# Layer-0 start-up: four staging buffers for the memory-weight pieces, a reordered load queue, and the bias-row widening split per head

A Trainium2 kernel in raw Bass, reviewed for correctness before it was run.

## The reference

~~~python
import jax, jax.numpy as jnp
from jax import lax
import numpy as np
D_MODEL = 1024
BATCH = 1
SEQ = 2048
DEPTH = 2
DEC_BATCH = 8
DEC_SEQ = 16
PAST_LEN = 128
CHUNK = 64
N_PAST_CHUNKS = 8
PAST_BAND = N_PAST_CHUNKS * CHUNK
BAND = (N_PAST_CHUNKS + 1) * CHUNK
MIX_WIDTH = 3 * D_MODEL // 4
X_WIDTH = D_MODEL // 4
D_INNER = MIX_WIDTH + X_WIDTH
HD_A = 64
H_A = MIX_WIDTH // HD_A
REL_CLIP = 128
DK_B = 128
DV_B = 128
H_B = MIX_WIDTH // DK_B
H_X = 4
HD_X = X_WIDTH // H_X
N_MEM = 256
N_MIXERS = 2
N_A = (DEPTH + 1) // 2
N_B = DEPTH // 2
D_PROJ = 3 * MIX_WIDTH + X_WIDTH + D_INNER
EPS = 1e-6
NEG = -1e30
F32 = jnp.float32
kernel_name = 'hybrid_streaming_encoder_step'
def rmsnorm(x, g):
    x32 = x.astype(F32)
    y = x32 * lax.rsqrt(jnp.mean(x32 * x32, axis=-1, keepdims=True) + EPS)
    return (y * g.astype(F32)).astype(x.dtype)
def heads(t, h, d):
    return t.reshape(*t.shape[:-1], h, d)
def rel_bias_lookup(table, dist):
    idx = jnp.clip(dist, -REL_CLIP, REL_CLIP) + REL_CLIP
    return table[:, idx].astype(F32)
def band_attn_prompt(q, k, v, table):
    b, t = q.shape[:2]
    nc = t // CHUNK
    qc = q.reshape(b, nc, CHUNK, H_A, HD_A)
    pad = ((0, 0), (N_PAST_CHUNKS, 0), (0, 0), (0, 0), (0, 0))
    kp = jnp.pad(k.reshape(b, nc, CHUNK, H_A, HD_A), pad)
    vp = jnp.pad(v.reshape(b, nc, CHUNK, H_A, HD_A), pad)
    kb = jnp.concatenate([kp[:, j:j + nc] for j in range(N_PAST_CHUNKS + 1)], axis=2)
    vb = jnp.concatenate([vp[:, j:j + nc] for j in range(N_PAST_CHUNKS + 1)], axis=2)
    s = jnp.einsum('bcqhd,bckhd->bchqk', qc, kb).astype(F32) * (HD_A ** -0.5)
    dist = PAST_BAND + jnp.arange(CHUNK)[:, None] - jnp.arange(BAND)[None, :]
    s = s + rel_bias_lookup(table, dist)
    valid = (jnp.arange(BAND) // CHUNK)[None, :] >= (N_PAST_CHUNKS - jnp.arange(nc))[:, None]
    s = jnp.where(valid[None, :, None, None, :], s, NEG)
    p = jax.nn.softmax(s, axis=-1).astype(v.dtype)
    o = jnp.einsum('bchqk,bckhd->bcqhd', p, vb)
    return o.reshape(b, t, MIX_WIDTH)
def band_attn_sample(q, k, v, k_cache, v_cache, table):
    b, s_len = q.shape[:2]
    L = k_cache.shape[1]
    kk = jnp.concatenate([k_cache.astype(k.dtype), k], axis=1)
    vv = jnp.concatenate([v_cache.astype(v.dtype), v], axis=1)
    s = jnp.einsum('bqhd,bkhd->bhqk', q, kk).astype(F32) * (HD_A ** -0.5)
    dist = L + jnp.arange(s_len)[:, None] - jnp.arange(L + s_len)[None, :]
    s = s + rel_bias_lookup(table, dist)
    p = jax.nn.softmax(s, axis=-1).astype(v.dtype)
    o = jnp.einsum('bhqk,bkhd->bqhd', p, vv)
    return o.reshape(b, s_len, MIX_WIDTH)
def hgrn2_inputs(a, b, c, lb):
    q = heads(a, H_B, DK_B).astype(F32)
    z = heads(b, H_B, DK_B).astype(F32)
    i = heads(c, H_B, DV_B).astype(F32)
    lbh = lb.reshape(H_B, DK_B)
    log_f = jnp.logaddexp(jnp.log(lbh), jnp.log1p(-lbh) + jax.nn.log_sigmoid(z))
    k = (1.0 - lbh) * jax.nn.sigmoid(-z)
    return q, k, i, log_f
def hgrn2_block(S, q, k, i, log_f):
    t = q.shape[1]
    A = jnp.cumsum(log_f, axis=1)
    causal = jnp.tril(jnp.ones((t, t), dtype=bool))
    diff = A[:, :, None] - A[:, None, :]
    decay = jnp.exp(jnp.where(causal[None, :, :, None, None], diff, -jnp.inf))
    attn = jnp.einsum('bthk,btshk,bshk->bhts', q, decay, k)
    o = jnp.einsum('bhts,bshv->bthv', attn, i) + jnp.einsum('bthk,bhkv->bthv', q * jnp.exp(A), S)
    a_last = A[:, -1]
    S_new = jnp.exp(a_last)[..., None] * S + jnp.einsum('bshk,bshv->bhkv', k * jnp.exp(a_last[:, None] - A), i)
    return S_new, o
def hgrn2_prompt(q, k, i, log_f):
    b, t = q.shape[:2]
    nb = t // CHUNK
    def to_blocks(u):
        return u.reshape(b, nb, CHUNK, *u.shape[2:]).swapaxes(0, 1)
    S0 = jnp.zeros((b, H_B, DK_B, DV_B), F32)
    S, o = lax.scan(lambda S, xs: hgrn2_block(S, *xs), S0,
                    (to_blocks(q), to_blocks(k), to_blocks(i), to_blocks(log_f)))
    return S, o.swapaxes(0, 1).reshape(b, t, H_B, DV_B)
def hgrn2_out(o, g, dtype):
    o = rmsnorm(o, g.reshape(H_B, DV_B))
    return o.reshape(*o.shape[:-2], MIX_WIDTH).astype(dtype)
def mem_kv(mem, g, w):
    kv = rmsnorm(mem, g) @ w
    return heads(kv[..., :X_WIDTH], H_X, HD_X), heads(kv[..., X_WIDTH:], H_X, HD_X)
def cross_attn(q, mk, mv):
    s = jnp.einsum('bthd,bmhd->bhtm', q, mk.astype(q.dtype)).astype(F32) * (HD_X ** -0.5)
    p = jax.nn.softmax(s, axis=-1).astype(q.dtype)
    o = jnp.einsum('bhtm,bmhd->bthd', p, mv.astype(q.dtype))
    return o.reshape(*o.shape[:-2], X_WIDTH)
def in_proj(x, g, w):
    p = rmsnorm(x, g) @ w
    m = MIX_WIDTH
    return (p[..., :m], p[..., m:2 * m], p[..., 2 * m:3 * m],
            heads(p[..., 3 * m:3 * m + X_WIDTH], H_X, HD_X), p[..., 3 * m + X_WIDTH:])
def out_proj(x, mix_o, xq, mk, mv, gate, w):
    y = jnp.concatenate([mix_o, cross_attn(xq, mk, mv)], axis=-1) * jax.nn.silu(gate)
    return x + y @ w
def setup_inputs(seed: int = 0) -> dict:
    key = jax.random.key(seed)
    ks = jax.random.split(key, 18)
    band_len = min(PAST_BAND, PAST_LEN)
    def nrm(k, shape, s=1.0):
        return s * jax.random.normal(k, shape, F32)
    return {
        'x_prompt': nrm(ks[0], (BATCH, SEQ, D_MODEL)),
        'x_sample': nrm(ks[1], (DEC_BATCH, DEC_SEQ, D_MODEL)),
        'cache_a_k': nrm(ks[2], (N_A, DEC_BATCH, band_len, H_A, HD_A)),
        'cache_a_v': nrm(ks[3], (N_A, DEC_BATCH, band_len, H_A, HD_A)),
        'state_b': nrm(ks[4], (N_B, DEC_BATCH, H_B, DK_B, DV_B), 0.3),
        'cache_mem_k': nrm(ks[5], (DEPTH, DEC_BATCH, N_MEM, H_X, HD_X)),
        'cache_mem_v': nrm(ks[6], (DEPTH, DEC_BATCH, N_MEM, H_X, HD_X)),
        'mem_prompt': nrm(ks[7], (BATCH, N_MEM, D_MODEL)),
        'ln_g': 1.0 + nrm(ks[8], (DEPTH, D_MODEL), 0.02),
        'w_in': nrm(ks[9], (DEPTH, D_MODEL, D_PROJ), D_MODEL ** -0.5),
        'w_out': nrm(ks[10], (DEPTH, D_INNER, D_MODEL), D_INNER ** -0.5),
        'rel_bias_table': nrm(ks[11], (N_A, H_A, 2 * REL_CLIP + 1), 0.5),
        'lower_bounds': nrm(ks[12], (N_B, MIX_WIDTH)),
        'hgrn_norm_g': 1.0 + nrm(ks[13], (N_B, MIX_WIDTH), 0.02),
        'mem_norm_g': 1.0 + nrm(ks[14], (DEPTH, D_MODEL), 0.02),
        'w_mem_kv': nrm(ks[15], (DEPTH, D_MODEL, 2 * X_WIDTH), D_MODEL ** -0.5),
        'final_g': 1.0 + nrm(ks[16], (D_MODEL,), 0.02),
    }
def reference(x_prompt, x_sample, cache_a_k, cache_a_v, state_b, cache_mem_k, cache_mem_v, mem_prompt,
              ln_g, w_in, w_out, rel_bias_table, lower_bounds, hgrn_norm_g, mem_norm_g, w_mem_kv, final_g):
    lb_all = jnp.cumsum(jax.nn.softmax(lower_bounds.astype(F32), axis=0), axis=0)
    lb_all = lb_all - lb_all[:1]
    xp, xs = x_prompt, x_sample
    ak_p, av_p, sb_p, mk_pl, mv_pl, ak_s, av_s, sb_s = [], [], [], [], [], [], [], []
    for l in range(DEPTH):
        j = l // N_MIXERS
        mk_p, mv_p = mem_kv(mem_prompt, mem_norm_g[l], w_mem_kv[l])
        a_p, b_p, c_p, xq_p, g_p = in_proj(xp, ln_g[l], w_in[l])
        a_s, b_s, c_s, xq_s, g_s = in_proj(xs, ln_g[l], w_in[l])
        if l % N_MIXERS == 0:
            k_p, v_p = heads(b_p, H_A, HD_A), heads(c_p, H_A, HD_A)
            o_p = band_attn_prompt(heads(a_p, H_A, HD_A), k_p, v_p, rel_bias_table[j])
            k_s, v_s = heads(b_s, H_A, HD_A), heads(c_s, H_A, HD_A)
            o_s = band_attn_sample(heads(a_s, H_A, HD_A), k_s, v_s, cache_a_k[j], cache_a_v[j], rel_bias_table[j])
            keep = min(PAST_BAND, k_p.shape[1])
            ak_p.append(k_p[:, -keep:])
            av_p.append(v_p[:, -keep:])
            ak_s.append(k_s)
            av_s.append(v_s)
        else:
            S_p, o = hgrn2_prompt(*hgrn2_inputs(a_p, b_p, c_p, lb_all[j]))
            o_p = hgrn2_out(o, hgrn_norm_g[j], xp.dtype)
            S_s, o = hgrn2_block(state_b[j].astype(F32), *hgrn2_inputs(a_s, b_s, c_s, lb_all[j]))
            o_s = hgrn2_out(o, hgrn_norm_g[j], xs.dtype)
            sb_p.append(S_p.astype(xp.dtype))
            sb_s.append(S_s.astype(state_b.dtype))
        xp = out_proj(xp, o_p, xq_p, mk_p, mv_p, g_p, w_out[l])
        xs = out_proj(xs, o_s, xq_s, cache_mem_k[l], cache_mem_v[l], g_s, w_out[l])
        mk_pl.append(mk_p)
        mv_pl.append(mv_p)
    y_prompt = rmsnorm(xp, final_g)
    y_sample = rmsnorm(xs, final_g)
    return (y_prompt, y_sample, jnp.stack(ak_p), jnp.stack(av_p), jnp.stack(sb_p), jnp.stack(mk_pl), jnp.stack(mv_pl),
            jnp.stack(ak_s), jnp.stack(av_s), jnp.stack(sb_s))
_drawn_inputs = setup_inputs
def setup_inputs(seed=0):
    import zlib
    import numpy as np
    out = dict(_drawn_inputs(seed))
    spreads = {}
    factors = {'hgrn_norm_g': 6.024, 'mem_norm_g': 2.773, 'final_g': 2.858}
    for name, (base, spread) in spreads.items():
        noise = np.random.default_rng([zlib.crc32(name.encode()), seed]).standard_normal(out[name].shape)
        drawn = base * np.exp(spread * noise) if base else spread * noise
        out[name] = __import__('jax').numpy.asarray(drawn.astype(out[name].dtype))
    for name, factor in factors.items():
        out[name] = (out[name] * factor).astype(out[name].dtype)
    return out
~~~

## The kernel before

This version passed the check below.

Parts that the change does not touch are left out, as marked.

~~~python
from contextlib import ExitStack
import concourse.bass as bass
from concourse import mybir
F32 = mybir.dt.float32
F32R = mybir.dt.float32r
U32 = mybir.dt.uint32
ALU = mybir.AluOpType
ACT = mybir.ActivationFunctionType
AX_X = mybir.AxisListType.X
P = 128
D = 1024
KD = D // P
SEQ = 2048
NT = SEQ // P
TS = NT
NTOK = SEQ + P
SB, SL = 8, 16
MIX = 768
MG = MIX // P
HA, HD = 12, 64
HX = 4
NMEM = 256
XW = HX * HD
NG = (3 * MIX + XW + D) // P
CHUNK = 64
BAND = 640
CLIP = 128
EPS = 1e-6
DEPTH = 2
BIG = 1e30
GQ, GK, GV, GX, GG = 0, MG, 2 * MG, 3 * MG, 3 * MG + 2
HALF, SHALF = 2 * P, P // 2
PASSES, TERMS, WPAIRS = NT // 4, 7, NG // 2
STEPS = TERMS * WPAIRS
ORDER = [0, 1, 2] + list(range(GG // 2, NG // 2)) + list(range(3, GG // 2))
def place(step):
    p, r = divmod(step, STEPS)
    c, j = divmod(r, TERMS)
# ... lines 39 to 42 left out
BLOCKS = [(0, 512), (512, 512), (1024, 384), (1408, 384), (1792, 384)]
NBLK = len(BLOCKS)
def wait(eng, sem, value):
    if not (isinstance(value, int) and value <= 0):
        eng.wait_ge(sem, value)
def counted(eng, value):
    return value if isinstance(value, int) else eng.to_reg(value)
def sweep(eng, first, last, per, body):
    n = (last - first) // per
    for r in range(min(per, last - first)):
# ... lines 53 to 59 left out
class Semaphores:
    def __init__(self, nc, software):
        self.nc, self.held, self.ctx, self._software = nc, [], ExitStack(), software
    def __enter__(self):
        return self
    def __call__(self, name):
        self.held.append(self.ctx.enter_context(self.nc.semaphore(name)))
        return self.held[-1]
    def software(self, name):
        return self._software.enter_context(self.nc.semaphore(name))
# ... lines 70 to 82 left out
class Ahead:
    def __init__(self, sem, name):
        self.sem, self.loads = sem(name), []
    def issue(self, sp):
        for out, src in self.loads:
            sp.dma_start(out, src).then_inc(self.sem, 16)
    def wait(self, eng):
        eng.wait_ge(self.sem, 16 * len(self.loads))
class Keep:
    def __init__(self, sem, sb):
        self.extv = sb("extv", [HA, 768])
        self.kv = sb("kv", [P, 4, 2 * XW])
        self.s_row, self.s_ext, self.s_out = sem("keep_row"), sem("keep_ext"), sem("keep_out")
    def borrow(self, nc):
        with ExitStack() as shadow:
            self.wkv = [shadow.enter_context(nc.sbuf_tensor(f"bg_wkvb{i}", [P, 2, 2 * XW], F32)) for i in range(2)]
            self.sq = shadow.enter_context(nc.sbuf_tensor("bg_sq", [P, D], mybir.dt.bfloat16))
    def widen(self, eng, ext, ext_row):
        eng.wait_ge(self.s_row, 16)
        eng.dma_start(ext, ext_row.unsqueeze(1).to_broadcast([HA, P, 768])).then_inc(self.s_ext, 16)
class Early:
    COUNT, RING = 4, 6
    def __init__(self, sem, sb, w_in, neg_half):
        self.x = sb("np_x4", [P, self.COUNT, D])
        self.first = Ahead(sem, "pj1_first")
        self.first.buf = sb("pj1_wraw", [P, KD, 2 * P])
        self.w_pairs = w_in[1].rearrange("(k p) (c n) -> c p k n", p=P, n=2 * P)
        self.first.loads = [(self.first.buf[:], self.w_pairs[0])]
        self.ss, self.ms, self.rs = (sb(f"np_{n}", [P, NT + 1]) for n in ("ss", "ms", "rs"))
        self.junk = sb("np_junk", [P, D], mybir.dt.bfloat16)
# ... lines 113 to 129 left out
class Sample:
    STEPS = 4
    def __init__(self, sem, sb):
        self.ins = sb("sm_in", [P, 4, MIX])
        self.q, self.f, self.k, self.iT = (self.ins[:, i] for i in range(4))
# ... lines 135 to 158 left out
    def step(self, nc, dve, i):
# ... lines 160 to 169 left out
        nc.vector.tensor_tensor(two(self.km[2 * m], m)[:, :, 0], two(self.km[m], m)[:, :, 0],
                                tot[:, :, 1].to_broadcast([P, n, m]), ALU.mult)
        nc.vector.tensor_tensor(self.tm[2 * m].unsqueeze(2), tot[:, :, 0], tot[:, :, 1], ALU.mult).then_inc(self.s_st, 1)
    def carry(self, nc, act, i):
        m, two = 1 << (i - 1), self.two
# ... lines 175 to 181 left out
class Halves:
    SLOTS = TERMS + 2
    SUMS = {0: ((0, 0), (1, 1), ALU.add), 2: ((1, 0), (0, 0), ALU.subtract), 4: ((0, 1), (1, 1), ALU.subtract),
            5: ((0, 0), (0, 1), ALU.add), 6: ((1, 0), (1, 1), ALU.add)}
    PLAIN = {1: (0, 0), 3: (1, 1)}
    def __init__(self, nc, sem, l, sb, keep):
        self.sum, self.hi, self.lo = {}, {}, {}
        for i in [*range(TERMS, self.SLOTS), *range(TERMS)]:
# ... lines 190 to 193 left out
            with ExitStack() as shadow:
                self.sum[i] = shadow.enter_context(nc.sbuf_tensor(f"x{l}_sum{i}", [P, 4, n], F32))
            self.lo[i] = sb(f"x{l}_lo{i}", [P, 4, n], F32R)
        with ExitStack() as shadow:
            self.raw0 = {(r, h): shadow.enter_context(nc.sbuf_tensor(f"x{l}_raw0{r}{h}", [P, 4, HALF + SHALF], F32))
# ... lines 199 to 213 left out
    MADE = {0: {0: 1, 2: 2, 4: 3, 5: 4, 6: 5}, 1: {0: 1, 6: 2, 2: 3, 5: 4, 4: 5}}
    def add(self, nc, dve, p, j):
        a, b, op = self.SUMS[j]
        raw = self.raw if p else self.raw0
        if p:
            dve.wait_ge(self.s_add, 5 * p + self.MADE[1][j] - 1)
            if j == 5:
                dve.wait_ge(self.s_lo, TERMS * p + 2)
        nc.vector.tensor_tensor(self.source(p, j), raw[a][:], raw[b][:], op).then_inc(self.s_add, 1)
    def high(self, nc, act, p, j):
        if j in self.SUMS:
            act.wait_ge(self.s_add, 5 * p + self.MADE[min(p, 1)][j])
        nc.scalar.copy(self.of(self.hi, p, j), self.source(p, j)).then_inc(self.s_hi, 1)
    def low(self, nc, dve, p, j):
        dve.wait_ge(self.s_hi, TERMS * p + j + 1)
        nc.vector.tensor_tensor(self.of(self.lo, p, j), self.source(p, j), self.of(self.hi, p, j).bitcast(F32),
                                ALU.subtract).then_inc(self.s_lo, 1)
class Terms:
    SUMS = {0: ((0, 0), (1, 1), ALU.add), 1: ((1, 0), (1, 1), ALU.add), 3: ((0, 0), (0, 1), ALU.add),
            5: ((1, 0), (0, 0), ALU.subtract), 6: ((0, 1), (1, 1), ALU.subtract)}
    PLAIN = {2: (1, 1), 4: (0, 0)}
    ON_DVE, ON_POOL = (0, 1, 3), (5, 6)
    def __init__(self, sem, l, sb, sb_in, w_in, tsum):
        self.l, self.tsum = l, tsum
        self.pairs = w_in[l].rearrange("(k p) (c n) -> c p k n", p=P, n=2 * P)
        self.raw = [sb(f"pj{l}_wraw{i}", [P, KD, 2 * P]) for i in range(2)]
        self.hi, self.lo, self.sum = [], [], []
        for j in range(TERMS):
            self.hi.append(sb(f"pj{l}_wh{j}", [P, 4, P], F32R))
            with ExitStack() as shadow:
                self.sum.append(sb_in(shadow)(f"pj{l}_wt{j}", [P, 4, P]))
            self.lo.append(sb(f"pj{l}_wl{j}", [P, 4, P], F32R))
        self.first = [Ahead(sem, f"pj{l}_first{c}") for c in range(2)]
        for c in range(2):
            self.first[c].loads = [(self.raw[c][:], self.pairs[ORDER[c]])]
# ... lines 249 to 255 left out
    def source(self, step):
        p, c, j = place(step)
        return self.raw_of(c, self.PLAIN[j]) if p == 0 and j in self.PLAIN else self.sum[j][:]
    def loaded(self, eng, c):
        if c < 2:
            self.first[c].wait(eng)
        else:
            eng.wait_ge(self.s_w[c % 2], 16 * (c // 2))
    def summed(self, eng, c, j):
        if j in self.ON_DVE:
            eng.wait_ge(self.s_dve, len(self.ON_DVE) * c + self.ON_DVE.index(j) + 1)
        else:
            eng.wait_ge(self.s_pool, len(self.ON_POOL) * c + self.ON_POOL.index(j) + 1)
    def add(self, nc, eng, step):
        _, c, j = place(step)
        a, b, op = self.SUMS[j]
        self.loaded(eng, c)
        wait(eng, self.s_mm, step - TERMS + 1)
        on, done = (nc.vector, self.s_dve) if j in self.ON_DVE else (nc.gpsimd, self.s_pool)
        on.tensor_tensor(self.sum[j][:], self.raw_of(c, a), self.raw_of(c, b), op).then_inc(done, 1)
    def keep(self, sp, step):
        _, c, j = place(step)
        self.summed(sp, c, j)
        sp.dma_start(self.tsum[c, j], self.sum[j][:]).then_inc(self.s_tst[j], 16)
    def fetch(self, sp, step):
        p, c, j = place(step)
# ... lines 282 to 290 left out
    def high(self, nc, act, step):
# ... lines 292 to 299 left out
        nc.scalar.mul(self.hi[j][:], self.source(step), scale_of(c, self.l)).then_inc(self.s_hi, 1)
    def low(self, nc, dve, step):
        p, c, j = place(step)
        dve.wait_ge(self.s_hi, step + 1)
# ... lines 304 to 307 left out
class Chain:
    def __init__(self, eng, sem):
        self.eng, self.sem, self.n = eng, sem, 0
    def __call__(self, ins):
        self.n += 1
        ins.then_inc(self.sem, 1)
        self.eng.wait_ge(self.sem, self.n)
def hybrid_encoder(nc, x_prompt, x_sample, cache_a_k, cache_a_v, state_b, cache_mem_k, cache_mem_v, mem_prompt,
                   ln_g, w_in, w_out, rel_bias_table, lower_bounds, hgrn_norm_g, mem_norm_g, w_mem_kv, final_g,
# ... lines 317 to 319 left out
    with top, nc.allow_non_contiguous_dma(reason="channel vectors onto partitions, and the small bias table"):
        def dram(name, shape):
            return nc.dram_tensor(name, shape, F32, kind="Internal").ap()
        def sb_in(ctx):
            return lambda name, shape, dt=F32: ctx.enter_context(nc.sbuf_tensor(name, shape, dt))
        def sb_far_in(ctx):
            return lambda name, shape, dt=F32: ctx.enter_context(nc.sbuf_tensor(name, shape, dt, side="right"))
        def ps_in(ctx):
            return lambda name, shape, dt=F32: ctx.enter_context(nc.psum_tensor(name, shape, dt))
# ... lines 329 to 347 left out
        xs_t = x_sample.rearrange("b s d -> (b s) d")
        def x_of(t):
            return xs_t if isinstance(t, int) and t == TS else xp_t[t]
        with ExitStack() as ctx:
            with Semaphores(nc, software) as sem:
                sb0 = sb_in(ctx)
                with ExitStack() as shadow:
                    keep = Keep(sem, sb_in(shadow))
                x = Halves(nc, sem, 0, sb0, keep)
                w = Terms(sem, 0, sb0, sb_in, w_in, tsum)
                begin(nc, sem, sb_in, ps_in, locals(), x, w, x_of, keep)
                project(nc, sem, sb_in, ps_in, locals(), x, w, x_of, proj, keep, ext, ext_row)
        with ExitStack() as memory:
            with ExitStack() as outer:
                with Semaphores(nc, software) as sem1:
                    with ExitStack() as shadow:
                        early = Early(sem1, sb_far_in(shadow), w_in, neg_half)
                    with Semaphores(nc, software) as sem:
                        s_stx = prompt_band(nc, 0, sem, sb_in, sb_far_in, ps_in, locals(), early)
# ... lines 367 to 383 left out
                prompt_hgrn(nc, 1, sem, sb_in, ps_in, locals(), o_s, woh, wol)
def begin(nc, sem, sb_in, ps_in, v, x, w, x_of, keep):
    ident, g_ln, g_mem, g_hgrn, lb, lb1 = (v[n] for n in ("ident", "g_ln", "g_mem", "g_hgrn", "lb", "lb1"))
    neg_half, seqmask, mem_kT, mem_v, ext_row = (v[n] for n in ("neg_half", "seqmask", "mem_kT", "mem_v", "ext_row"))
    extv, kv, s_row, s_out = keep.extv, keep.kv, keep.s_row, keep.s_out
    RING, PIECES, PER = 3, 8, 2
    order = [TS, 0, "m0", "m1", 1, 2, 3]
    S_ALL = len(order)
    s_in = [sem(f"bg_in{i}") for i in range(RING)]
    s_wkv = [sem(f"bg_wkv{i}") for i in range(2)]
    s_gall, s_tab, s_const, s_turn, s_cols, s_extv, s_gt = (
        sem(f"bg_{n}") for n in ("gall", "tab", "const", "turn", "cols", "extv", "gt"))
    s_sq, s_ms, s_rs, s_xn, s_tp, s_xT = (sem(f"bg_{n}") for n in ("sq", "ms", "rs", "xn", "tp", "xT"))
    s_piece, s_kvev, s_kt, s_lbx, s_lbe, c_pool, c_dve = (
        sem(f"bg_{n}") for n in ("piece", "kvev", "kt", "lbx", "lbe", "cpool", "cdve"))
    def is_mem(s):
        return isinstance(order[s], str)
    def mem_before(s):
        return sum(is_mem(i) for i in range(s))
    def mem_rows(s):
        return int(order[s][1])
    LAST = S_ALL - 1
# ... lines 406 to 411 left out
    with ExitStack() as ctx:
# ... lines 413 to 420 left out
        TP = [[ps(f"bg_tp{i}{h}", [P, 512]) for h in range(2)] for i in range(2)]
        KV = [ps(f"bg_kv{i}", [P, 512]) for i in range(4)]
        with nc.Block() as block:
            @block.sync
            def _(sp):
                def load(s):
                    if s >= RING:
                        sp.wait_ge(s_tp, 2 * (s - RING) + 2)
                    if is_mem(s):
                        t = mem_rows(s)
                        src = v["mem_prompt"][0, t * P:(t + 1) * P]
                    else:
                        src = x_of(order[s])
                    sp.dma_start(xt[s % RING][:], src).then_inc(s_in[s % RING], 16)
                def piece(j):
                    l, c = divmod(j, PIECES // DEPTH)
                    wait(sp, s_piece, j - 1)
                    rows = slice(c * PER * P, (c + 1) * PER * P)
                    sp.dma_start(wkv[j % 2][:], v["w_mem_kv"][l, rows].rearrange("(k p) n -> p k n", p=P)
                                 ).then_inc(s_wkv[j % 2], 16)
                def outputs(l):
                    for t in range(2):
                        i = 2 * l + t
                        sp.wait_ge(s_kvev, i + 1)
                        for out, cols in ((v["mem_k_prompt"], slice(0, XW)), (v["mem_v_prompt"], slice(XW, 2 * XW))):
                            sp.dma_start(out[l, 0, t * P:(t + 1) * P].rearrange("p h d -> p (h d)"), kv[:, i, cols]
                                         ).then_inc(s_out, 16)
                load(0)
                load(1)
                load(2)
                piece(0)
                load(3)
                piece(1)
                load(4)
                load(5)
                piece(2)
                load(6)
                sp.wait_ge(s_extv, 1)
                sp.dma_start(ext_row, extv[:]).then_inc(s_row, 16)
                piece(3)
                w.first[0].issue(sp)
                for j in range(4, PIECES):
                    piece(j)
                w.first[1].issue(sp)
                for j in (0, 1, 3):
                    w.keep(sp, j)
                outputs(0)
                outputs(1)
            @block.scalar
            def _(act):
                at = 0
                for src, n in ((v["ln_g"], DEPTH * KD), (v["mem_norm_g"], DEPTH * KD), (v["hgrn_norm_g"], MG),
                               (v["lower_bounds"], MG)):
                    act.dma_start(gall[at:at + n], src.rearrange("l (k p) -> (l k) p", p=P)).then_inc(s_gall, 16)
                    at += n
                act.dma_start(tab[:], v["rel_bias_table"][0]).then_inc(s_tab, 16)
# ... lines 477 to 480 left out
                def values(l):
                    act.wait_ge(s_piece, PIECES // DEPTH * (l + 1))
                    for t in range(2):
                        nc.scalar.copy(kv[:, 2 * l + t], KV[2 * l + t][:]).then_inc(s_kvev, 1)
                def keys(l):
                    act.wait_ge(s_kt, l + 1)
# ... lines 487 to 491 left out
                for s in range(S_ALL):
                    if s + 2 < S_ALL:
                        square(s + 2)
                    if s == 3:
                        act.wait_ge(s_lbx, 1)
                        nc.scalar.activation(lbe[:], lbd[:], ACT.Exp).then_inc(s_lbe, 1)
                    if s == LAST:
                        act.wait_ge(x.s_raw, x.evacuated)
                        for j in range(4):
                            x.high(nc, act, 0, j)
                            w.high(nc, act, j)
                            if j == 1:
                                values(0)
                        x.high(nc, act, 0, 4)
                        x.high(nc, act, 0, 5)
                keys(0)
                values(1)
                keys(1)
            @block.gpsimd
            def _(pool):
                link = Chain(pool, c_pool)
# ... lines 513 to 525 left out
            def _(dve):
# ... lines 527 to 550 left out
                for s in range(S_ALL):
# ... lines 552 to 564 left out
                    else:
                        for h in range(2):
# ... lines 567 to 569 left out
                            if order[s] == TS:
                                for i, at in enumerate((0, HALF)):
                                    nc.vector.tensor_tensor(x.raw0[h, i][:, :, at:at + SHALF], turned[:, :, i * SHALF:(i + 1) * SHALF],
                                                            gain.to_broadcast([P, 4, SHALF]), ALU.mult).then_inc(x.s_raw, 1)
                            else:
                                i, at = order[s] // 2, order[s] % 2 * P + (SHALF if order[s] < 2 else 0)
# ... lines 576 to 579 left out
                        link(nc.vector.reciprocal(lbr[:], lbe[:]))
                        link(nc.vector.tensor_tensor(lb[:], lbe[:], lbr[:], ALU.mult))
                        link(nc.vector.tensor_tensor(lb[:], lb[:], lb[:], ALU.subtract))
                        nc.vector.tensor_scalar(lb1[:], lb[:], -1.0, 1.0, ALU.mult, ALU.add)
                dve.wait_ge(x.s_raw, x.evacuated)
                for j in (0, 2, 4, 5):
                    x.add(nc, dve, 0, j)
                for j in w.ON_DVE:
                    w.add(nc, dve, j)
                for j in range(4):
                    x.low(nc, dve, 0, j)
                    w.low(nc, dve, j)
                x.low(nc, dve, 0, 4)
                x.low(nc, dve, 0, 5)
                dve.wait_ge(s_kvev, 2)
                nc.vector.tensor_copy(mem_v[:, 0], kv[:, 0:2, XW:2 * XW])
                dve.wait_ge(s_kvev, 4)
                nc.vector.tensor_copy(mem_v[:, 1], kv[:, 2:4, XW:2 * XW])
            @block.tensor
            def _(pe):
                def tile(s):
                    pe.wait_ge(s_xn, s + 1)
                    if s >= 2:
# ... lines 603 to 608 left out
                                                  xt[s % RING][:, k * P:(k + 1) * P], ident[:])
                        if k % 4 == 3:
                            ins.then_inc(s_tp, 1)
                def product(n):
                    j, r = divmod(n, 4)
                    l, c = divmod(j, PIECES // DEPTH)
                    kk, t = divmod(r, 2)
                    k = c * PER + kk
                    if r == 0:
                        pe.wait_ge(s_wkv[j % 2], 16 * (j // 2 + 1))
                        if j == 0:
                            pe.wait_ge(s_xT, 8)
                    ins = nc.tensor.matmul(KV[2 * l + t][:], xT[l][:, k, t * P:(t + 1) * P], wkv[j % 2][:, kk],
                                           start=(k == 0), stop=(k == KD - 1))
                    if r == 3:
                        ins.then_inc(s_piece, 1)
                def keys(l):
                    for t in range(2):
                        i = 2 * l + t
                        pe.wait_ge(s_kvev, i + 1)
                        for g in range(2):
                            ins = nc.tensor.transpose(KV[i][:, g * P:(g + 1) * P], kv[:, i, g * P:(g + 1) * P], ident[:])
                    ins.then_inc(s_kt, 1)
                pe.wait_ge(c_pool, 2)
                pe.wait_ge(s_gall, 64)
                nc.tensor.transpose(KV[0][:, 0:44], gall[:], ident[0:44, 0:44]).then_inc(s_turn, 1)
                for s in range(S_ALL):
                    tile(s)
# ... lines 637 to 642 left out
def project(nc, sem, sb_in, ps_in, v, x, w, x_of, proj, keep, ext, ext_row):
    l = 0
    ident, g_ln, neg_half = v["ident"], v["g_ln"], v["neg_half"]
    ALL, TILES = PASSES * STEPS, 4 * (PASSES - 1)
# ... lines 647 to 651 left out
    RAWS = x.evacuated
# ... lines 653 to 656 left out
    GATES = [c for c in range(WPAIRS) if kind_of(c) == gate]
# ... lines 658 to 664 left out
    with ExitStack() as ctx:
        sb, ps = sb_in(ctx), ps_in(ctx)
        nat = [sb(f"pj{l}_nat{i}", [P, D]) for i in range(2)]
        WIDE = 2 * (HALF + SHALF)
# ... lines 669 to 674 left out
        TP = ps(f"pj{l}_tp", [P, 512])
        BANK = [B1[:], B52[:, 1], B4[:], B52[:, 0], B3[:], B76[:, 1], B76[:, 0]]
# ... lines 677 to 689 left out
        with nc.Block() as block:
            @block.sync
            def _(sp):
# ... lines 693 to 707 left out
                for t in range(ALL + 2 * TERMS):
# ... lines 709 to 711 left out
                    step = t - 3 + TERMS
                    if t >= 3 and step < STEPS and step % TERMS in w.SUMS:
                        w.keep(sp, step)
                    if t >= 9 and (t - 9) % TERMS == 0 and pair(t - 9) < PASSES * WPAIRS and kind_of(pair(t - 9) % WPAIRS) != gate:
                        store(pair(t - 9))
                    if t >= 13 and (t - 13) % TERMS == 0 and pair(t - 13) < PASSES * WPAIRS and kind_of(pair(t - 13) % WPAIRS) == gate:
                        store(pair(t - 13))
                for i in range(2):
                    sp.wait_ge(s_st[i], stored(PASSES * WPAIRS - 2 + i))
                sp.wait_ge(keep.s_ext, 16)
            @block.gpsimd
            def _(pool):
                def load_raw(c):
                    pool.wait_ge(w.s_dve, len(w.ON_DVE) * (c - 1))
                    pool.wait_ge(w.s_pool, len(w.ON_POOL) * (c - 1))
                    pool.wait_ge(w.s_lo, TERMS * (c - 2) + 5)
                    pool.dma_start(w.raw[c % 2][:], w.pairs[ORDER[c]]).then_inc(w.s_w[c % 2], 16)
                def load_tile(i):
                    wait(pool, s_tp, 2 * (i - 1))
# ... lines 731 to 748 left out
            def _(act):
# ... lines 750 to 775 left out
                        ins = nc.scalar.mul(x.raw[kh, r // 2][:, k, (r % 2) * P:(r % 2 + 1) * P], TP[:, k * P:(k + 1) * P],
                                            g_ln[:, l, 4 * kh + k:4 * kh + k + 1])
                        ins.then_inc(x.s_raw, 1) if k == 3 else None
                w.high(nc, act, 4)
                act.wait_ge(x.s_raw, x.evacuated)
                x.high(nc, act, 0, 6)
                w.high(nc, act, 5)
                w.high(nc, act, 6)
                for t in range(ALL + 2 * TERMS):
                    if place(t) == (2, 2, 0):
                        keep.widen(act, ext, ext_row)
                    if t >= 1 and t - 1 < ALL and (t - 1) % TERMS in (0, 1, 3):
                        copy(t - 1)
                    step = t - 2 + TERMS
                    if t >= 2 and step < STEPS:
                        w.high(nc, act, step)
                    step = t - 3 + TERMS
                    if STEPS <= step < ALL:
                        w.high(nc, act, step)
                    for row, lag in ((1, 8), (0, 9)):
# ... lines 796 to 799 left out
                    if p < PASSES - 1:
# ... lines 801 to 808 left out
                        for at, term in ((2, 2), (3, 3), (4, 4), (5, 5), (6, 6)):
                            if (c, j) == (WPAIRS - 1, at):
                                act.wait_ge(s_mm, STEPS * (p + 1) - TERMS + term - 1)
                                x.high(nc, act, p + 1, term)
            @block.vector
            def _(dve):
# ... lines 815 to 842 left out
                for t in range(ALL + 2 * TERMS):
# ... lines 844 to 859 left out
                    if p < PASSES - 1:
# ... lines 861 to 867 left out
                        for at, term in (((9, 4), 0), ((10, 0), 6), ((10, 5), 2), ((11, 5), 5), ((12, 1), 4)):
                            if (c, j) == at:
                                dve.wait_ge(x.s_raw, RAWS + 8 * (p + 1))
                                if p == 0 and term == 0:
                                    dve.wait_ge(keep.s_out, 128)
                                    dve.wait_ge(keep.s_row, 16)
                                x.add(nc, dve, p + 1, term)
                        for at, term in (((10, 2), 0), ((11, 1), 1)):
# ... lines 876 to 909 left out
def norm_project(nc, sem, sb_in, sb_far_in, ps_in, x_mid, xraw, xh, xl, early, s_stx, ident, g_ln, lb, lb1,
                 proj, kgate, samp, cache_mem_k, cache_mem_v):
    l = 1
    RING, BANKS, EARLY = early.RING, 3, early.COUNT
# ... lines 914 to 919 left out
    TAIL, LASTS = NG - 2, NBLK * (NG - 2)
# ... lines 921 to 923 left out
    HALVES = 2 * (NT + 1)
    PIECES = [(0, 256, False), (256, 256, True)] + [(at, n, True) for at, n in BLOCKS[1:]]
    TURNS = [[(4, 5), (6, 7)], [(8, 9, 10, 11), (12, 13, 14, 15)], [(16, 17, 18), (19, 20, 21)],
# ... lines 927 to 938 left out
    with ExitStack() as ctx:
# ... lines 940 to 953 left out
        TP = [ps(f"np_tp{i}", [P, 512]) for i in range(BANKS)]
        with nc.Block() as block:
# ... lines 956 to 964 left out
            def _(sp):
# ... lines 966 to 987 left out
                def load_sample():
# ... lines 989 to 994 left out
                    for i in range(2):
                        sp.dma_start(samp.raw[:, SB * i:SB * (i + 1)], mk[:, SB * i:SB * (i + 1)]).then_inc(samp.s_lk[i], 16)
                for n in range(2 * NBLK):
                    c, (at, w) = pair_block(n)
# ... lines 999 to 1073 left out
            def _(dve):
# ... lines 1075 to 1078 left out
                def gain(c, p):
                    wait(dve, s_w, (c - p) * 8)
                    wait(dve, s_wl, c)
                    nc.vector.tensor_tensor(wg[:], wraw[:, :, p * P:(p + 1) * P],
                                            g_ln[:, l].unsqueeze(2).to_broadcast([P, KD, P]), ALU.mult).then_inc(s_wg, 1)
                def rest(c, p):
                    dve.wait_ge(s_wh, c + 1)
                    nc.vector.tensor_tensor(wl[p][:], wg[:], wh[p][:].bitcast(F32), ALU.subtract).then_inc(s_wl, 1)
                dve.wait_ge(early.s_ko, 16 * 5)
                first.wait(dve)
                gain(0, 0)
                dve.wait_ge(early.s_last, 16)
# ... lines 1091 to 1197 left out
def sample_mix(nc, sem, sb_in, ps_in, v, o_s, woh, wol, samp):
    ident, proj, seqmask, neg_half = v["ident"], v["proj"], v["seqmask"], v["neg_half"]
    l, LEVELS, QUADS, QR, H3 = 1, 5, 4, 32, MG // 2
    OWN, ROWS = 5, [4, 5, 6, 7, 0, 1, 2, 3]
# ... lines 1202 to 1211 left out
    with ExitStack() as ctx:
# ... lines 1213 to 1231 left out
        XA = ps("sm_X", [P, 4 * 512])
        X = [XA[:, 512 * i:512 * (i + 1)] for i in range(4)]
        TP = [ps(f"sm_TP{i}", [P, 512]) for i in range(2)]
        OB = ps("sm_OB", [P, 1024])
# ... lines 1236 to 1245 left out
        with nc.Block() as block:
# ... lines 1247 to 1420 left out
            def _(dve):
                link = Chain(dve, c_dve)
                def place(i):
                    dve.wait_ge(s_lv, i + 1)
                    dve.wait_ge(c_pool, masked(i))
# ... lines 1426 to 1439 left out
                def spread_keys(h):
                    wait(dve, s_kv, h - 1)
                    nc.vector.tensor_tensor(kz[h % 2][:], knat[:, h * P:(h + 1) * P].unsqueeze(1).to_broadcast([P, 2, P]),
                                            ind[:].unsqueeze(2).to_broadcast([P, 2, P]), ALU.mult).then_inc(s_kz, 1)
                def update(h):
                    dve.wait_ge(s_kv, h + 1)
# ... lines 1446 to 1554 left out
def prompt_band(nc, l, sem, sb_in, sb_far_in, ps_in, v, early):
    ident, proj, mem_kT, mem_v, seqmask = (v[n] for n in ("ident", "proj", "mem_kT", "mem_v", "seqmask"))
    PAIRS, RING, LOW = KD, 5, 3
    TILES = NT + 1
    U_ALL = TILES * PAIRS
    XP, QUADS, QR = HX // 2, 4, 32
    SWIDE = 2 * P + P
# ... lines 1562 to 1574 left out
    with ExitStack() as ctx:
# ... lines 1576 to 1601 left out
        SC = [ps(f"pb_SC{h}", [P, 1024]) for h in range(2)]
        TP = ps("pb_TP", [P, 1024])
        OB = ps("pb_OB", [P, 512])
        OP = ps("pb_OP", [P, 512])
# ... lines 1606 to 1610 left out
        KEYS = [own, late, [own[0]], [late[0]], [vspare[:, 0]], [own[0]], [late[0]], [vspare[:, 1]]]
        VALS = [[vspare[:, 0], vspare[:, 1]], [vspare[:, 2], kspare], [own[1]], [late[1]], [vspare[:, 1]], [own[1]], [late[1]],
# ... lines 1613 to 1639 left out
        with nc.Block() as block:
            @block.sync
            def _(sp):
# ... lines 1643 to 1682 left out
                def band_bias(part, s_in):
                    sp.dma_start(bias[:, :, part], bass.AP(v["ext"].tensor, P - 1 + part.start,
                                                           [[767, P], [P * 768, HA], [1, part.stop - part.start]])).then_inc(s_in, 16)
                def store_values(T):
                    sp.wait_ge(s_va, T + 1)
# ... lines 1688 to 1773 left out
            def _(pool):
# ... lines 1775 to 1778 left out
                def spread(u):
# ... lines 1780 to 1782 left out
                    nc.gpsimd.tensor_copy(rb[u % 2][:].rearrange("p (h n) -> p h n", n=HD),
                                          rs[:, at:at + 2].unsqueeze(2).to_broadcast([P, 2, HD])).then_inc(s_rb, 1)
                for u in range(U_ALL):
                    T, p = step(u)
# ... lines 1787 to 1808 left out
            def _(pe):
# ... lines 1810 to 1958 left out
                def turn_keys(n, T):
# ... lines 1960 to 1969 left out
                    six(lambda g: kring[:, g, slot * P:(slot + 1) * P]).then_inc(s_tk, 1)
                def project(job, first, last):
                    for n in range(first, last):
                        c, part = divmod(n, 3)
# ... lines 1974 to 2128 left out
            def _(act):
                def exp(u, h):
# ... lines 2131 to 2137 left out
                    nc.scalar.activation(se[u % 2][h][:, 0:n], src[:, 0:n], ACT.Exp, bias=mn[:, at:at + 1], scale=-1.0,
                                         accum_out=tot[:, at:at + 1]).then_inc(s_exp, 1)
                def low(u, h):
                    T, p = step(u)
                    at = low_of(tiles_of(T, p)) * P
# ... lines 2143 to 2197 left out
def prompt_hgrn(nc, l, sem, sb_in, ps_in, v, o_s, woh, wol):
    ident, proj, mem_kT, mem_v, neg_half = (v[n] for n in ("ident", "proj", "mem_kT", "mem_v", "neg_half"))
    LEVELS, MASKED, STEPS, CHUNKS, LATE = 8, 6, 7, 2 * KD, 12
    JOBS = NT + 1
# ... lines 2202 to 2213 left out
    with ExitStack() as ctx:
# ... lines 2215 to 2241 left out
        SC = [ps(f"hg_SC{i}", [P, 512]) for i in range(3)]
        TP = ps("hg_TP", [P, 1024])
        OB = [ps(f"hg_OB{i}", [P, 512]) for i in range(2)]
        OP = ps("hg_OP", [P, 512])
        GROUPS = (0, 1, 2, 6, 3, 4, 5, 7)
# ... lines 2247 to 2266 left out
        with nc.Block() as block:
            @block.sync
            def _(sp):
# ... lines 2270 to 2277 left out
                def load_tile(t):
                    if t:
                        sp.wait_ge(s_lv, 2 * LEVELS * (t - 1) + 4)
                        sp.wait_ge(s_st, STEPS * (t - 1) + 1)
                        sp.wait_ge(s_ca, STEPS * (t - 1) + 1)
                    for buf, src in ((q, cols(GQ, MG, t)), (f, cols(GK, MG, t)),
                                     (k, v["kgate"][:, :, t * P:(t + 1) * P].rearrange("g p n -> p g n"))):
# ... lines 2285 to 2311 left out
            def _(pool):
# ... lines 2313 to 2334 left out
                def spread(t):
                    pool.wait_ge(s_inv, t + 1)
                    wait(pool, s_kn, 2 * t)
                    nc.gpsimd.tensor_copy(rb[:], rs[:].unsqueeze(2).to_broadcast([P, HX, HD])).then_inc(s_rb, 1)
                def final_power(job):
                    at = job % 2
# ... lines 2341 to 2372 left out
            N_INIT = 2 + 3 * (MASKED - 1) + 3
            @block.tensor
            def _(pe):
# ... lines 2376 to 2388 left out
                def level(t, i, c):
# ... lines 2390 to 2394 left out
                    else:
                        pe.wait_ge(s_st, STEPS * t + i - 1)
                        pe.wait_ge(s_ca, STEPS * t + i - 1)
                    sc = claim(t, (i, c))
                    for h, hs, at in heads_of(c):
# ... lines 2400 to 2416 left out
                def turn_outputs(job, c):
# ... lines 2418 to 2428 left out
                    ins.then_inc(s_ot, 1)
                def project(job, first, last):
                    for c in range(first, last):
                        half, s = divmod(c, KD)
# ... lines 2433 to 2471 left out
                def turn_keys(t):
                    pe.wait_ge(s_st, STEPS * t + STEPS)
                    pe.wait_ge(s_ca, STEPS * t + STEPS)
                    pe.wait_ge(s_rb, t + 1)
                    pe.wait_ge(s_xa, t + 1)
# ... lines 2477 to 2557 left out
            def _(dve):
# ... lines 2559 to 2607 left out
                def step(t, i):
                    m = 1 << (i - 1)
                    if i == 1:
                        dve.wait_ge(s_q1, t + 1)
                        wait(dve, s_ca, STEPS * t)
                    else:
                        dve.wait_ge(s_st, STEPS * t + i - 1)
                        dve.wait_ge(s_ca, STEPS * t + i - 1)
                    n = MIX // (2 * m)
                    tot_m = two(tm[m], 1)
                    nc.vector.tensor_tensor(two(qm[2 * m], m)[:, :, 1], two(qm[m], m)[:, :, 1],
                                            tot_m[:, :, 0].to_broadcast([P, n, m]), ALU.mult)
                    nc.vector.tensor_tensor(two(km[2 * m], m)[:, :, 0], two(km[m], m)[:, :, 0],
                                            tot_m[:, :, 1].to_broadcast([P, n, m]), ALU.mult)
                    nc.vector.tensor_tensor(tm[2 * m][:].unsqueeze(2), tot_m[:, :, 0], tot_m[:, :, 1], ALU.mult).then_inc(s_st, 1)
                def place(t, i, c):
                    dve.wait_ge(s_lv, 2 * LEVELS * t + 2 * i + c + 1)
                    if i:
# ... lines 2626 to 2704 left out
            def _(act):
                def carry(t, i):
# ... lines 2707 to 2709 left out
                    else:
                        act.wait_ge(s_st, STEPS * t + i - 1)
                        act.wait_ge(s_ca, STEPS * t + i - 1)
                    nc.scalar.copy(two(qm[2 * m], m)[:, :, 0], two(qm[m], m)[:, :, 0])
                    nc.scalar.copy(two(km[2 * m], m)[:, :, 1], two(km[m], m)[:, :, 1]).then_inc(s_ca, 1)
# ... lines 2715 to 2786 left out
_INS = ['x_prompt', 'x_sample', 'cache_a_k', 'cache_a_v', 'state_b', 'cache_mem_k', 'cache_mem_v', 'mem_prompt',
        'ln_g', 'w_in', 'w_out', 'rel_bias_table', 'lower_bounds', 'hgrn_norm_g', 'mem_norm_g', 'w_mem_kv', 'final_g']
_OUTS = [(1, 2048, 1024), (8, 16, 1024), (1, 1, 512, 12, 64), (1, 1, 512, 12, 64), (1, 1, 6, 128, 128),
         (2, 1, 256, 4, 64), (2, 1, 256, 4, 64), (1, 8, 16, 12, 64), (1, 8, 16, 12, 64), (1, 8, 6, 128, 128)]
def kernel(**inputs):
# ... lines 2792 to 2797 left out
    for name in _INS:
        a = _np.ascontiguousarray(inputs[name])
        arrays[f"in_{name}_dram"] = a
        args.append(nc.dram_tensor(f"in_{name}_dram", a.shape, _mybir.dt.from_np(a.dtype), kind="ExternalInput").ap())
    for i, shape in enumerate(_OUTS):
        args.append(nc.dram_tensor(f"out_{i}_dram", shape, F32, kind="ExternalOutput").ap())
# ... lines 2804 to 2807 left out
~~~

## The change

The start-up phase is meant to stop stalling on the memory key/value weights. Two more staging buffers are borrowed from the space of the second raw weight pair, so the first four pieces can be loaded without waiting for the PE, and the first projection weights are fetched earlier. The ACT and DVE orders are adjusted so that values and low parts are ready sooner. The broadcast of the bias row to DRAM becomes twelve small DMAs spread over the second pass instead of one large one.

~~~diff
--- before.py
+++ after.py
@@ -96,11 +96,14 @@
     def borrow(self, nc):
         with ExitStack() as shadow:
             self.wkv = [shadow.enter_context(nc.sbuf_tensor(f"bg_wkvb{i}", [P, 2, 2 * XW], F32)) for i in range(2)]
             self.sq = shadow.enter_context(nc.sbuf_tensor("bg_sq", [P, D], mybir.dt.bfloat16))
-    def widen(self, eng, ext, ext_row):
+    def borrow_more(self, sb_in):
+        with ExitStack() as shadow:
+            self.wkv += [sb_in(shadow)(f"bg_wkvb{i}", [P, 2, 2 * XW]) for i in (2, 3)]
+    def widen(self, eng, ext, ext_row, h):
         eng.wait_ge(self.s_row, 16)
-        eng.dma_start(ext, ext_row.unsqueeze(1).to_broadcast([HA, P, 768])).then_inc(self.s_ext, 16)
+        eng.dma_start(ext[h:h + 1], ext_row[h:h + 1].unsqueeze(1).to_broadcast([1, P, 768])).then_inc(self.s_ext, 16)
 class Early:
     COUNT, RING = 4, 6
     def __init__(self, sem, sb, w_in, neg_half):
         self.x = sb("np_x4", [P, self.COUNT, D])
@@ -232,12 +235,15 @@
     SUMS = {0: ((0, 0), (1, 1), ALU.add), 1: ((1, 0), (1, 1), ALU.add), 3: ((0, 0), (0, 1), ALU.add),
             5: ((1, 0), (0, 0), ALU.subtract), 6: ((0, 1), (1, 1), ALU.subtract)}
     PLAIN = {2: (1, 1), 4: (0, 0)}
     ON_DVE, ON_POOL = (0, 1, 3), (5, 6)
-    def __init__(self, sem, l, sb, sb_in, w_in, tsum):
+    def __init__(self, sem, l, sb, sb_in, w_in, tsum, keep):
         self.l, self.tsum = l, tsum
         self.pairs = w_in[l].rearrange("(k p) (c n) -> c p k n", p=P, n=2 * P)
-        self.raw = [sb(f"pj{l}_wraw{i}", [P, KD, 2 * P]) for i in range(2)]
+        self.raw = [sb(f"pj{l}_wraw0", [P, KD, 2 * P])]
+        if keep:
+            keep.borrow_more(sb_in)
+        self.raw.append(sb(f"pj{l}_wraw1", [P, KD, 2 * P]))
         self.hi, self.lo, self.sum = [], [], []
         for j in range(TERMS):
             self.hi.append(sb(f"pj{l}_wh{j}", [P, 4, P], F32R))
             with ExitStack() as shadow:
@@ -353,9 +359,9 @@
                 sb0 = sb_in(ctx)
                 with ExitStack() as shadow:
                     keep = Keep(sem, sb_in(shadow))
                 x = Halves(nc, sem, 0, sb0, keep)
-                w = Terms(sem, 0, sb0, sb_in, w_in, tsum)
+                w = Terms(sem, 0, sb0, sb_in, w_in, tsum, keep)
                 begin(nc, sem, sb_in, ps_in, locals(), x, w, x_of, keep)
                 project(nc, sem, sb_in, ps_in, locals(), x, w, x_of, proj, keep, ext, ext_row)
         with ExitStack() as memory:
             with ExitStack() as outer:
@@ -389,9 +395,10 @@
     RING, PIECES, PER = 3, 8, 2
     order = [TS, 0, "m0", "m1", 1, 2, 3]
     S_ALL = len(order)
     s_in = [sem(f"bg_in{i}") for i in range(RING)]
-    s_wkv = [sem(f"bg_wkv{i}") for i in range(2)]
+    HELD = [0, 1, 2, 3, 0, 1, 0, 1]
+    s_wkv = [sem(f"bg_wkv{i}") for i in range(4)]
     s_gall, s_tab, s_const, s_turn, s_cols, s_extv, s_gt = (
         sem(f"bg_{n}") for n in ("gall", "tab", "const", "turn", "cols", "extv", "gt"))
     s_sq, s_ms, s_rs, s_xn, s_tp, s_xT = (sem(f"bg_{n}") for n in ("sq", "ms", "rs", "xn", "tp", "xT"))
     s_piece, s_kvev, s_kt, s_lbx, s_lbe, c_pool, c_dve = (
@@ -433,12 +440,13 @@
                         src = x_of(order[s])
                     sp.dma_start(xt[s % RING][:], src).then_inc(s_in[s % RING], 16)
                 def piece(j):
                     l, c = divmod(j, PIECES // DEPTH)
-                    wait(sp, s_piece, j - 1)
+                    if j >= 4:
+                        sp.wait_ge(s_piece, j - 3 if j < 6 else j - 1)
                     rows = slice(c * PER * P, (c + 1) * PER * P)
-                    sp.dma_start(wkv[j % 2][:], v["w_mem_kv"][l, rows].rearrange("(k p) n -> p k n", p=P)
-                                 ).then_inc(s_wkv[j % 2], 16)
+                    sp.dma_start(wkv[HELD[j]][:], v["w_mem_kv"][l, rows].rearrange("(k p) n -> p k n", p=P)
+                                 ).then_inc(s_wkv[HELD[j]], 16)
                 def outputs(l):
                     for t in range(2):
                         i = 2 * l + t
                         sp.wait_ge(s_kvev, i + 1)
@@ -451,20 +459,22 @@
                 piece(0)
                 load(3)
                 piece(1)
                 load(4)
+                piece(2)
                 load(5)
-                piece(2)
+                piece(3)
                 load(6)
+                w.first[0].issue(sp)
+                piece(4)
+                piece(5)
                 sp.wait_ge(s_extv, 1)
                 sp.dma_start(ext_row, extv[:]).then_inc(s_row, 16)
-                piece(3)
-                w.first[0].issue(sp)
-                for j in range(4, PIECES):
-                    piece(j)
                 w.first[1].issue(sp)
+                piece(6)
                 for j in (0, 1, 3):
                     w.keep(sp, j)
+                piece(7)
                 outputs(0)
                 outputs(1)
             @block.scalar
             def _(act):
@@ -499,9 +509,9 @@
                         act.wait_ge(x.s_raw, x.evacuated)
                         for j in range(4):
                             x.high(nc, act, 0, j)
                             w.high(nc, act, j)
-                            if j == 1:
+                            if j == 0:
                                 values(0)
                         x.high(nc, act, 0, 4)
                         x.high(nc, act, 0, 5)
                 keys(0)
@@ -585,13 +595,12 @@
                 for j in (0, 2, 4, 5):
                     x.add(nc, dve, 0, j)
                 for j in w.ON_DVE:
                     w.add(nc, dve, j)
+                for j in range(6):
+                    x.low(nc, dve, 0, j)
                 for j in range(4):
-                    x.low(nc, dve, 0, j)
                     w.low(nc, dve, j)
-                x.low(nc, dve, 0, 4)
-                x.low(nc, dve, 0, 5)
                 dve.wait_ge(s_kvev, 2)
                 nc.vector.tensor_copy(mem_v[:, 0], kv[:, 0:2, XW:2 * XW])
                 dve.wait_ge(s_kvev, 4)
                 nc.vector.tensor_copy(mem_v[:, 1], kv[:, 2:4, XW:2 * XW])
@@ -614,12 +623,12 @@
                     l, c = divmod(j, PIECES // DEPTH)
                     kk, t = divmod(r, 2)
                     k = c * PER + kk
                     if r == 0:
-                        pe.wait_ge(s_wkv[j % 2], 16 * (j // 2 + 1))
+                        pe.wait_ge(s_wkv[HELD[j]], 16 * HELD[:j + 1].count(HELD[j]))
                         if j == 0:
                             pe.wait_ge(s_xT, 8)
-                    ins = nc.tensor.matmul(KV[2 * l + t][:], xT[l][:, k, t * P:(t + 1) * P], wkv[j % 2][:, kk],
+                    ins = nc.tensor.matmul(KV[2 * l + t][:], xT[l][:, k, t * P:(t + 1) * P], wkv[HELD[j]][:, kk],
                                            start=(k == 0), stop=(k == KD - 1))
                     if r == 3:
                         ins.then_inc(s_piece, 1)
                 def keys(l):
@@ -717,9 +726,9 @@
                     if t >= 13 and (t - 13) % TERMS == 0 and pair(t - 13) < PASSES * WPAIRS and kind_of(pair(t - 13) % WPAIRS) == gate:
                         store(pair(t - 13))
                 for i in range(2):
                     sp.wait_ge(s_st[i], stored(PASSES * WPAIRS - 2 + i))
-                sp.wait_ge(keep.s_ext, 16)
+                sp.wait_ge(keep.s_ext, 16 * HA)
             @block.gpsimd
             def _(pool):
                 def load_raw(c):
                     pool.wait_ge(w.s_dve, len(w.ON_DVE) * (c - 1))
@@ -781,10 +790,10 @@
                 x.high(nc, act, 0, 6)
                 w.high(nc, act, 5)
                 w.high(nc, act, 6)
                 for t in range(ALL + 2 * TERMS):
-                    if place(t) == (2, 2, 0):
-                        keep.widen(act, ext, ext_row)
+                    if STEPS <= t < STEPS + TERMS * HA and t % TERMS == 2:
+                        keep.widen(act, ext, ext_row, (t - STEPS) // TERMS)
                     if t >= 1 and t - 1 < ALL and (t - 1) % TERMS in (0, 1, 3):
                         copy(t - 1)
                     step = t - 2 + TERMS
                     if t >= 2 and step < STEPS:
~~~

## The check

The check is the build for the chip, then a run in the instruction-level simulator with its race detector on. The run must end, and the outputs must be finite and agree with the reference within bounds. The ways it can end:

A. it passes
B. a data race: two accesses to the same memory (SBUF, PSUM or DRAM) that nothing orders, a PSUM bank conflict among them
C. a semaphore race: a wait that different increments can meet, or an increment or clear that is not ordered with a wait and can change what the wait sees
D. deadlock or hang: instructions wait on each other for ever, whether the build finds the cycle, the simulator stops, or the run times out
E. NaN or inf turns up in an output or on the way
F. wrong values: finite, but they differ from the reference by more than the check allows
G. a read of memory that was never written or still holds another tile's data, or an access out of bounds
H. the build refuses the kernel: no space, an operand or instruction that the hardware rules do not allow, or a check of the builder such as low-precision accumulation
I. the chip stops the program with an error

## The review, before the run

**Borrowed staging buffers against `w.first[1]` (least trust).** `borrow_more` allocates `bg_wkvb2` and `bg_wkvb3` in a shadow stack that closes at once. The next allocation is `self.raw.append(sb(f"pj{l}_wraw1", [P, KD, 2 * P]))`.
- Each staging buffer is 2·512·4 = 4096 bytes per partition, and `wraw1` is 8·256·4 = 8192 bytes. The two buffers therefore cover `raw[1]` exactly. The file uses the same trick for `borrow` and for `sum`/`lo`.
- Pieces 2 and 3 are written by SP DMAs into `wkv[2]` and `wkv[3]` and read by PE in `product(8..15)`. `s_piece` reaches 4 when those reads are done.
- `w.first[1].issue(sp)` writes all of `raw[1]`. `Ahead.issue` contains no wait, so it needs `s_piece >= 4` from earlier on the SP queue.
- The SP waits before it are `s_tp >= 8` at most (from `load(6)`), `s_piece >= 1` in `piece(4)`, `s_piece >= 2` in `piece(5)` (`j - 3 if j < 6`), and `s_extv >= 1`.
- The first sufficient wait is `s_piece >= 5` in `piece(6)`, which comes one line after the issue.

`s_extv` cannot supply the missing order. In the old queue SP waited on `s_extv` before it issued `piece(3)`, and that version finished. Its increment therefore does not depend on piece 3 being consumed, and the diff does not touch its producer.

`s_tp >= 8` only says that tile 3 was transposed, and the first product needs `s_xT >= 8` after that. The write of `raw[1]` is thus unordered with the PE reads of `wkv[3]` and of `wkv[2]`. It is also unordered with the piece-3 DMA into the same bytes, because SP never waits for `s_wkv[3]` and one queue does not order the writes of two DMAs (the Trainium skill's DMA page).

The window is real. After `s_piece` = 2, eight fp32 matmuls of 512 columns remain on PE, while SP has only `piece(5)` and the small `ext_row` DMA to issue first. The old order issued `w.first[1]` after every piece, into a buffer that nothing shared.

**The other staging slots.** `HELD = [0,1,2,3,0,1,0,1]`. Piece 4 reuses buffer 0 after `s_piece >= 1`, and piece 5 reuses buffer 1 after 2. Piece 6 waits 5 (piece 4 consumed), and piece 7 waits 6. PE waits for 16 times the running count, so 32 for pieces 4 and 5 and 48 for 6 and 7. At most one DMA per semaphore is outstanding. Safe.

**Progress.** `piece(7)` now follows `w.keep(0,1,3)`, which needs the DVE sums, which need `x.s_raw` and so PE's last tile. This would cycle only if the hidden PE loop ran piece-7 products before `tile(6)`; that is unlikely but not visible. ACT's earlier `values(0)` needs `s_piece >= 4`, and pieces 0–3 are issued without needing ACT's later work.

**DVE reorder.** `x.low` 0..5 before `w.low` 0..3 needs `x.s_hi` up to 6. ACT gets there using the `w.add` results that DVE has already produced. `x.s_lo` and `w.s_lo` keep their own counting order. Safe.

**Widening.** STEPS = 7·14 = 98. The condition holds at t = 100, 107, …, 177, which is twelve trips with h = 0..11. Increments total 192, matching `16 * HA`. Rows are disjoint in `ext`, and each DMA waits `s_row`. The source and destination shapes are both [1, 128, 768]. Safe.

**Space, shapes and numerics.** The borrowed pair adds no SBUF beyond `wraw1`. Two more semaphores are small. `Keep` is truthy, and the `Terms` call is updated. The arithmetic itself is unchanged.

If the race were not reported, on a chip `KV` could be computed partly from `w_in` data and the memory keys and values could be wrong.

Chances: A 3%, B 86%, C 1%, D 4%, E 0.5%, F 3%, G 1%, H 1%, I 0.5%.

Forecast: B

## The result

The version failed with a data race.

~~~text
RaceCondition: Single-core race (core 0)
WRITE(pj0_wraw1) without proper synchronization with prior op READ(bg_wkvb2) which is PE instruction #59, but this WRITE is only synchronized with PE instructions through #49. The current op is SDMA packets on HWDGE queue of SP (qSPDynamicHW) engines 0,1,2,3,4,5,6,7,8,9,10,11,12,13,14,15 (#15 on engine 0).
Prior Instruction I-387 :  PE Matmult out=[dt.float32@bg_kv1_set:[[512, 128], [1, 512]]] in=[dt.float32@bg_wkvb2_set:[[1024, 128], [1, 512]], dt.float32@bg_xT0_set+1152:[[2048, 128], [1, 128]]] start_tensor_calc=False stop_tensor_calc=False tile_size=(128, 128) tile_position=(0, 0) 
Current Instruction I-74 :  SP DMACopy out=[dt.float32@pj0_wraw1_set:[[2048, 128], [256, 8], [1, 256]]] in=[dt.float32@in_w_in_dram_set+256:[[3584, 128], [458752, 8], [1, 256]]] queue=qSPDynamicHW mode=Copy oob_is_err=True cce_op=AluOpType.bypass single_packet=False ant_dge_precooked=True  update:S[pj0_first1]+=16
~~~

## The repair

A later version passed the same check. Against the failing version:

~~~diff
--- before.py
+++ after.py
@@ -463,20 +463,20 @@
                 piece(2)
                 load(5)
                 piece(3)
                 load(6)
                 w.first[0].issue(sp)
                 piece(4)
                 piece(5)
                 sp.wait_ge(s_extv, 1)
                 sp.dma_start(ext_row, extv[:]).then_inc(s_row, 16)
+                piece(6)
                 w.first[1].issue(sp)
-                piece(6)
                 for j in (0, 1, 3):
                     w.keep(sp, j)
                 piece(7)
                 outputs(0)
                 outputs(1)
             @block.scalar
             def _(act):
                 at = 0
                 for src, n in ((v["ln_g"], DEPTH * KD), (v["mem_norm_g"], DEPTH * KD), (v["hgrn_norm_g"], MG),
~~~

## Why

**The shared bytes.** `borrow_more` allocates two `[P, 2, 2 * XW]` buffers, `bg_wkvb2` and `bg_wkvb3`, inside `with ExitStack() as shadow:`. That stack closes at once, so the next allocation, `pj0_wraw1`, may take the same space. Each staging buffer is 2·512·4 = 4096 bytes per partition and `pj0_wraw1` is 8·256·4 = 8192 bytes. The message confirms the overlap for `bg_wkvb2`. For `bg_wkvb3` it follows from the sizes and the allocation order.

**The two accesses.**
- The write is `w.first[1].issue(sp)`. Its source offset, `in_w_in_dram_set+256`, is column pair 1, which is `pairs[ORDER[1]]`.
- The read takes `xT0` at offset 1152 = 4·256 + 128, so k = 4 and t = 1, and it writes `bg_kv1`. In `product(n)` that is l = 0, c = 2, kk = 0, r = 1, hence j = 2 and n = 9. It is the second of piece 2's four matmuls.

**What orders them.** `Ahead.issue` has no wait, so only earlier waits on the SP queue can help. Against PE these are:
- `load(3)` to `load(6)`: `s_tp` >= 2, 4, 6 and last 2·(6−3)+2 = 8.
- `piece(4)`: `s_piece` >= 1.
- `piece(5)`: `s_piece` >= 2, from `j - 3 if j < 6`.

`s_piece` rises once per piece, on r == 3. The value 2 therefore covers `product(7)` and nothing later. Pieces 2 and 3, `product(8)` to `product(15)`, are read from the borrowed buffers, and all of them come after it. The wait on `s_extv` adds no later PE order either, since the message puts the limit at #49.

The instruction numbers agree. One transpose of `gall`, five tiles of eight transposes and eight products make 49. One more tile and two products then make 59. This count assumes how the left-out loop interleaves tiles and products and that the waits carry no numbers, so it is a consistency check and not proof.

**Why it appeared.** The earlier version issued `w.first[1]` after every piece, with two staging buffers taken by `borrow`. The change made `pj0_wraw1` share space with two new buffers and also moved its load forward, ahead of the first wait that covers their readers.

**The repair.** It moves `piece(6)` above `w.first[1].issue(sp)`. `piece(6)` waits for `s_piece` >= 5 on the same SP queue, so PE has finished pieces 0 to 4, including every read of `bg_wkvb2` and `bg_wkvb3`.

The same wait orders the two staging DMAs. PE waited for `s_wkv[2]` and `s_wkv[3]` to reach 16 before reading them, so they had landed before the load is issued. This is a true order between writer and readers. It cures the fault rather than silencing the report.

**Unrelated lines.** `HELD` and its counts, the earlier `w.first[0].issue(sp)`, the per-head `widen`, the move of `values(0)` and the DVE reordering are unchanged by the repair, and that version passed.

**Not settled.** The message names one pair. That the load was equally unordered with the reads of `bg_wkvb3`, and with the DMA of piece 3, follows from the printed code and the limit of #49 but was not reported. The runs do not show whether values would have come out wrong.

## On a chip

Yes, it could do harm: if the `w_in` load lands before PE has read pieces 2 and 3, layer 0's memory keys and values are computed partly from the wrong weights. The two writes are also unordered, since the Trainium skill's page "DMA: Bandwidth & Descriptors" says that sharing a queue or engine does not order the writes of two DMAs, so a late piece could instead damage `pj0_wraw1`. This rests on the code and that page; nothing shown measures how often the timing would lose.

## The review in hindsight

The review was right. The deciding step was to list every SP wait ahead of `w.first[1].issue(sp)` with its number and compare the strongest, `s_piece >= 2`, with the 4 needed. It then noted that the first sufficient wait, `s_piece >= 5` in `piece(6)`, "comes one line after the issue". The repair swaps exactly those two lines.

One step proves less than it claims. The `s_extv` argument uses the old order, in which SP waited on `s_extv` before issuing `piece(3)`. That rules out that `s_extv` implies piece 3 was consumed, so it settles `bg_wkvb3`. It says nothing of piece 2, which the old queue had issued before that wait. Yet the review concludes for "`wkv[3]` and of `wkv[2]`", and the buffer in the message is `bg_wkvb2`. The message's "only synchronized with PE instructions through #49" closes that gap. The forecast did not depend on it, because the race on `bg_wkvb3` was enough.

## What to carry to other kernels

When a buffer is placed over the space of a later one, each write of the later buffer must be ordered after every other instruction meant to come before it that reads or writes the same bytes through the earlier one, and likewise the other way round where the two buffers take turns, even where the two names do not meet in the code. When loads in an issue queue are reordered, take each load that moved or that lost a wait ahead of it, list the waits still ahead of it on that queue, and compare the largest value per semaphore with the count that the last reader produces. A wait that belongs to the next load protects nothing issued before it. A wait on the reader's completion can also order the staging DMA, if the reader itself waited for that DMA to land.
